# A change to a kernel

A Trainium2 kernel in raw Bass. Each change is traced through the code before it is run; then its result is given, and at the end why.

## The inputs

From the reference program:

~~~python
D_MODEL = 1024
BATCH = 1
SEQ = 256
DEPTH = 1
MEM_LEN = 256
NORM_EPS = 1e-6
SSD_HEAD_DIM = 64
SSD_HEADS = D_MODEL // SSD_HEAD_DIM
SSD_INNER = SSD_HEADS * SSD_HEAD_DIM
SSD_GROUPS = 4
SSD_HEADS_PER_GROUP = SSD_HEADS // SSD_GROUPS
SSD_STATE = 128
SSD_CONV = 4
SSD_CHUNK = 128
SSD_CONV_CH = SSD_INNER + 2 * SSD_GROUPS * SSD_STATE
FOX_HEAD_DIM = 128
FOX_HEADS = D_MODEL // FOX_HEAD_DIM
FOX_INNER = FOX_HEADS * FOX_HEAD_DIM
Q_BLOCK = 128
N_BRANCH = 2
IN_SPLITS = (SSD_INNER, SSD_CONV_CH, SSD_HEADS, FOX_INNER, FOX_INNER, FOX_INNER, FOX_HEADS, N_BRANCH * D_MODEL)
IN_COLS = sum(IN_SPLITS)
X_HEADS = 4
X_HEAD_DIM = D_MODEL // X_HEADS
N_EXPERTS = 32
TOP_K = 4
D_EXPERT = D_MODEL
SWIGLU_ALPHA = 1.702
SWIGLU_LIMIT = 7.0
EXPERT_BLOCK = 128
kernel_name = 'hybrid_ssd_fox_moe_layer'
~~~

The reference program's inputs, by name, type and shape:

~~~text
x: float32 [1, 256, 1024]
mem: float32 [1, 256, 1024]
norm_mix_g: float32 [1, 1024]
w_in: float32 [1, 1024, 8216]
conv_w: float32 [1, 4, 2048]
conv_b: float32 [1, 2048]
dt_bias: float32 [1, 16]
a_log: float32 [1, 16]
d_skip: float32 [1, 16]
ssd_norm_g: float32 [1, 1024]
w_ssd_branch: float32 [1, 1024, 1024]
b_forget: float32 [1, 8]
w_fox_branch: float32 [1, 1024, 1024]
b_gates: float32 [1, 2, 1024]
w_out: float32 [1, 1024, 1024]
norm_cross_g: float32 [1, 1024]
norm_mem_g: float32 [1, 1024]
w_cross_q: float32 [1, 1024, 1024]
w_cross_kv: float32 [1, 1024, 2048]
w_cross_o: float32 [1, 1024, 1024]
norm_ffn_g: float32 [1, 1024]
w_router: float32 [1, 1024, 32]
b_router: float32 [1, 32]
w_expert_in: float32 [1, 32, 1024, 2048]
b_expert_in: float32 [1, 32, 2048]
w_expert_out: float32 [1, 32, 1024, 1024]
b_expert_out: float32 [1, 32, 1024]
norm_final_g: float32 [1024]
~~~

## The kernel

This version passes the check below. Parts that the changes do not touch are left out, as marked.

~~~python
from contextlib import ExitStack
import numpy as np
import concourse.bass as bass
from concourse import mybir
D = 1024
S = 256
P = 128
KT = D // P
TB = S // P
SSD_H, SSD_P = 16, 64
SSD_G = 4
FOX_H = 8
# ... lines 13 to 15 left out
SLOTS = 64
# ... lines 17 to 32 left out
def layer_program(nc, x, mem, norm_mix_g, w_in, conv_w, conv_b, dt_bias, a_log, d_skip, ssd_norm_g,
# ... lines 34 to 41 left out
    def add(name, w, col0, *numbers):
# ... lines 43 to 67 left out
    SPLIT = {"u": 0, "yssd": 4, "mu": 8, "merged": 12, "u2": 16}
# ... lines 69 to 72 left out
    PJ = 3
    with ExitStack() as ctx:
        def sb(name, shape, dt=f32):
            return ctx.enter_context(nc.sbuf_tensor(name, shape, dt))
        def sem(name):
            return ctx.enter_context(nc.semaphore(name))
        PAGE = 2048
        arena = sb("arena", [P, 25 * PAGE])
        arena_at = nc.sbuf_base - 4 * 25 * PAGE
        def page(n, count=PAGE, at=0):
            return arena[:, n * PAGE + at:n * PAGE + at + count]
# ... lines 84 to 87 left out
        xin = tiles(page(0), TB)
# ... lines 89 to 107 left out
        raw_w = [w_raw[:, j, :, :] for j in range(2)]
        w_hi = rounded("w_hi", 12, [P, 4, KT, P])
        w_lo = rounded("w_lo", 10, [P, 4, KT, P])
        splits = {}
        for name, first in (("A", 16), ("B", 18), ("C", 8)):
            splits[name] = [rounded(f"{name}_{part}", first + j, [P, KT, S]) for j, part in enumerate(("hi", "lo"))]
        A_, B_, C_ = splits["A"], splits["B"], splits["C"]
        muT = tiles(page(20), KT)
        sq = tiles(page(21), KT)
        hT = tiles(page(22), KT)
        xtok = tiles(page(22), TB)
        uT = tiles(page(23), KT)
        def w_at(at, n):
            return page(12, n, at)
        xgs, xgT, glu, sig, lin, actT, ys = (w_at(512 * j, 512) for j in range(7))
        sgT, sg = w_at(3584, 256), w_at(3840, 256)
        outsb = tiles(page(1), TB)
# ... lines 125 to 132 left out
        prow = late[:, 1024:1152]
        prow2 = late[0:16, 1152:1280]
        raw, sp, af = (tiles(late[:, at:at + 48], TB) for at in (1280, 1328, 1376))
        dt = tiles(late[:, 1424:1456], TB)
        alog, dall = late[:, 1456:1472], late[:, 1472:1488]
        dsk, bdf = late[:, 1488:1496], late[:, 1496:1520]
        W_AT = (0, 2, 4, 6, 8, 10, 14, 16, 18, 20, 23)
        prow3 = late[0:2, 1536:2048]
        b1raw = tiles(page(1), 2)
        gfin = sb("gfin", [P, D])[:, :]
        b1p = sb("b1p", [P, 2, 512], f32r)
        halves = sb("halves", [P, P])
        selb = sb("selb", [P, P], f32r)
        pe1x = sb("pe1x", [P, NI])
        ident = sb("ident", [P, P])
        tri = sb("tri", [P, 384])
        c_d = sb("c_d", [P, 1])
# ... lines 150 to 155 stand in the diff
        st = sb("st", [P, TB])
        gst = sb("gst", [P, TB, SSD_G])
        mx = sb("mx", [P, 2, 2])
        warm = st[:, 0:1]
        rsum = sb("rsum", [P, 2, 2])
        rinv = sb("rinv", [P, 2, 2])
# ... lines 162 to 170 left out
        def table(n, rows=P):
            at = [next(table_at) for _ in range(n)][0]
# ... lines 173 to 188 left out
        further = slice(NE, NI)
        sel = wrt[:, 0:4, :].rearrange("p k n -> p (k n)")
        i8 = sb("i8", [P, TB, 8], u32)
        smal = sb("smal", [P, TB, 4])
        ec = sb("ec", [NE, 8])
        meta = sb("meta", [1, NI + 1], i32)
# ... lines 195 to 207 stand in the diff
        squared = sem("squared")
        sq_summed = sem("sq_summed")
        ms_psum, ms_root, st_ready, ms_rows, normed, normed_tiles = (sem("ms_psum"), sem("ms_root"), sem("st_ready"),
                                                       sem("ms_rows"), sem("normed"), sem("normed_tiles"))
# ... lines 212 to 228 left out
        x_psum, x_max, x_exp, x_norm = sem("x_psum"), sem("x_max"), sem("x_exp"), sem("x_norm")
        xpt_psum, xpt_copied, xo_psum, ox_hi, ox_lo = (sem("xpt_psum"), sem("xpt_copied"),
# ... lines 231 to 238 stand in the diff
        table_ready, item_psum, item_ready, meta_ready = (
            sem("table_ready"), sem("item_psum"), sem("item_ready"), sem("meta_ready"))
# ... lines 241 to 249 left out
        xg_psum, xg_copied, xgt_psum, xgt_ready = (sem("xg_psum"), sem("xg_copied"),
                                                   sem("xgt_psum"), sem("xgt_ready"))
# ... lines 252 to 258 stand in the diff
            last = CHUNKS * (NE - 2)
            if n < last:
# ... lines 261 to 297 left out
        def _(sp_):
            for half in range(2):
                cols = slice(512 * half, 512 * (half + 1))
                sp_.dma_start(xin[:, :, cols], x[0][:, cols].rearrange("(b p) d -> p b d", p=P)).then_inc(ld_xs[half], 16)
            def load(u):
                if u >= 2:
                    sp_.wait_ge(w_lo_ready, 2 * (u - 1))
                sp_.dma_start(raw_w[u % 2], units[u][2].rearrange("(k p) n -> p k n", p=P)).then_inc(w_loaded[u % 2], 16)
            def piece(m, k):
                n, h, cols = m // 2, m % 2, slice(PAGE * k, PAGE * (k + 1))
# ... lines 308 to 313 stand in the diff
            sp_.dma_start(bdf[:, 0:16], dt_bias[0].partition_broadcast(P)).then_inc(ld_small, 16)
# ... lines 315 to 321 stand in the diff
                if u == unit("fox", 1):
                    sp_.wait_ge(f_psum, FOX_H)
                    for g in range(4):
                        sp_.dma_start(b1raw[32 * g:32 * (g + 1), :, :], b_ein[0].rearrange("e (b j) -> e b j", b=2)).then_inc(ld_b1, 16)
            sp_.wait_ge(a_lo_ready, SPLIT["merged"] + 4)
            sp_.wait_ge(b1_ready, 2)
            ahead = [(0, 0), (0, 1), (1, 0), (1, 1), (2, 0), (2, 1), (10, 0), (10, 1)]
            for u in range(unit("out", 3), unit("cv", 1)):
                load(u)
                if ahead:
                    if ahead[0] == (10, 0):
                        sp_.wait_ge(a_lo_ready, SPLIT["u2"] + 4)
                    piece(*ahead.pop(0))
            load(unit("cv", 1))
            sp_.wait_ge(w_done, 2 * unit("cq", 3) + 2)
# ... lines 337 to 353 left out
            sp_.wait_ge(w_done, 2 * (NU - 1))
            piece(5, 0)
            sp_.wait_ge(w_done, 2 * NU)
# ... lines 357 to 359 left out
            sp_.wait_ge(ms_psum, 2)
            piece(9, 1)
            sp_.dma_start(gfin, norm_final_g.partition_broadcast(P)).then_inc(ld_g, 16)
            owner = {e_slot(m // 2, m % 2): m for m in range(11)}
            for n in range(CHUNKS, CHUNKS * NE):
                for h in range(2):
# ... lines 366 to 378 left out
                    if n >= PIECES:
                        for k in range(2):
                            cols = slice(PAGE * k, PAGE * (k + 1))
                            sp_.dma_start(e_half(n, h)[:, cols], e_source(n, h)[:, cols]).then_inc(last_loaded[n - PIECES][2 * h + k], 16)
# ... lines 383 to 396 left out
                    for s in range(CHUNKS):
                        whole(sp_, e, s, s)
# ... lines 399 to 405 stand in the diff
        def _(pool):
            done = [0]
# ... lines 408 to 411 left out
            nc.gpsimd.memset(ident[:, :], 0.0).then_inc(pool_chain, 1)
# ... lines 413 to 416 left out
            nc.gpsimd.affine_select(out=ident[:, :], in_=ident[:, :], compare_op=ALU.not_equal, fill=1.0,
                                    base=0, pattern=[[-1, P]], channel_multiplier=1).then_inc(consts, 1)
            nc.gpsimd.memset(c_d[:, :], 1.0 / D).then_inc(consts, 1)
            nc.gpsimd.memset(eps[:, :], EPS).then_inc(consts, 1)
            for at in (0, 256):
                nc.gpsimd.affine_select(out=tri[:, at:at + P], in_=tri[:, at:at + P], compare_op=ALU.is_ge,
                                        fill=0.0, base=0, pattern=[[1, P]], channel_multiplier=-1).then_inc(consts, 1)
                nc.gpsimd.affine_select(out=fmask[:, at:at + P], in_=fmask[:, at:at + P], compare_op=ALU.is_ge,
                                        fill=MASKED, base=0, pattern=[[-1, P]], channel_multiplier=1).then_inc(consts, 1)
            nc.gpsimd.memset(c_g[:, :], 1.0 / 256).then_inc(consts, 1)
            nc.gpsimd.memset(c_s[:, :], -float(SLOTS)).then_inc(consts, 1)
            link(nc.gpsimd.iota(iotai[:, :, :], pattern=[[0, 2], [1, NI]], base=0, channel_multiplier=0))
            nc.gpsimd.tensor_copy(iota[:, :, :], iotai[:, :, :]).then_inc(consts, 1)
            link(nc.gpsimd.iota(rowi[:, :], pattern=[[0, 1]], base=0, channel_multiplier=1))
            nc.gpsimd.tensor_copy(rowf[:, :], rowi[:, :]).then_inc(consts, 1)
            nc.gpsimd.memset(xb[:, :, 0:4], 0.0).then_inc(consts, 1)
            pool.wait_ge(consts, 12)
            link(nc.gpsimd.memset(halves[:, :], 0.0))
            for h in range(2):
                rows = slice(64 * h, 64 * (h + 1))
                link(nc.gpsimd.memset(halves[rows, rows], 1.0))
            nc.gpsimd.tensor_scalar(islot[:, :, :], iota[:, :, :], -NO_SLOT, None, ALU.add).then_inc(pool_chain, 1)
            for b in range(2):
                nc.gpsimd.tensor_scalar(ifurther[:, b, :], iota[0:NE, 0, :], float(b - NE), None, ALU.add).then_inc(pool_chain, 1)
            for b in range(MAX_EXTRA):
# ... lines 442 to 453 stand in the diff
                                    ALU.mult).then_inc(wrt_ready, 1)
            pool.wait_ge(cb_ready, SSD_G)
            def group_squares(g):
                pool.wait_ge(gsq, 2 * g + 2)
                nc.gpsimd.tensor_tensor(sq[:, 2 * g, :], sq[:, 2 * g, :], sq[:, 2 * g + 1, :], ALU.add).then_inc(gsq_summed, 1)
            for h in range(SSD_H):
# ... lines 460 to 462 left out
                nc.gpsimd.tensor_tensor(dm[h % 4], dm[h % 4], cbm[:, h // 4, :], ALU.mult).then_inc(s_mt, 1)
            group_squares(3)
            for n in range(2):
# ... lines 466 to 468 left out
                nc.gpsimd.tensor_tensor(sq[:, 0, :], sq[:, 0, :], sq[:, 1, :], ALU.add).then_inc(sq_summed, 1)
            pool.wait_ge(w_done, 2 * NU)
# ... lines 471 to 473 left out
        def _(pe):
            mm = nc.tensor.matmul
            idn = ident[:, :]
            def transposes(src, n):
# ... lines 478 to 483 stand in the diff
                        for tb in range(TB):
                            at = (c % 2) * S + tb * P
                            last = nc.tensor.transpose(ps[:, 4 + j, at:at + P], src[:, tb, c * P:(c + 1) * P], idn)
                    last.then_inc(tr_psum, 1)
            def mean_squares(squares, count, summed=0):
                for c in range(KT):
# ... lines 490 to 493 left out
                    elif c % 2 == 0:
                        pe.wait_ge(squares, count + c // 2 + 1)
# ... lines 496 to 498 left out
                last.then_inc(ms_psum, 1)
            def inverse_rows(n):
                pe.wait_ge(st_ready, n + 1)
                for tb in range(TB):
                    last = mm(ps[:, 3, tb * P:(tb + 1) * P], st[:, tb:tb + 1].to_broadcast([P, P]), idn,
                              start=True, stop=True)
                last.then_inc(ms_rows, 1)
            def project(name, n, act, ready=None, between=None):
                u = unit(name, n)
                a_hi, a_lo = act
                if u >= PJ:
                    on_act, count = drained(u - PJ)
                    pe.wait_ge(act_drained if on_act else dve_drained, count)
                def tile_ready(k):
                    if ready and k % ready[2] == 0:
                        pe.wait_ge(ready[0], ready[1] + k // ready[2] + 1)
                for j in range(2):
                    o = ps[:, u % PJ, j * 256:(j + 1) * 256]
                    if name in BY_TOKEN:
                        pe.wait_ge(w_lo_ready, 2 * u + 2)
                        slots, rows = slice(2 * (u % 2), 2 * (u % 2) + 2), slice(j * P, (j + 1) * P)
                        for k in range(KT):
                            wh, wl = w_hi[:, slots, k, :], w_lo[:, slots, k, :]
                            mm(o, a_hi[:, k, rows], wh, start=(k == 0), stop=False)
                            mm(o, a_hi[:, k, rows], wl, start=False, stop=False)
                            last = mm(o, a_lo[:, k, rows], wh, start=False, stop=(k == KT - 1))
                    else:
                        pe.wait_ge(w_lo_ready, 2 * u + j + 1)
                        s = (2 * u + j) % 4
                        for k in range(KT):
                            if j == 0:
                                tile_ready(k)
                            mm(o, w_hi[:, s, k, :], a_hi[:, k, :], start=(k == 0), stop=False)
                            mm(o, w_hi[:, s, k, :], a_lo[:, k, :], start=False, stop=False)
                            last = mm(o, w_lo[:, s, k, :], a_hi[:, k, :], start=False, stop=(k == KT - 1))
                        if j == 0:
                            last.then_inc(w_done, 1)
                            if between:
                                between()
# ... lines 538 to 552 stand in the diff
                project("xbc", n, A_)
            project("xbc", 4, A_)
            pe.wait_ge(normed, 1)
# ... lines 556 to 562 stand in the diff
                for k in range(KT):
                    last = mm(ps[:, 5, 32 * tb:32 * tb + 24], uT[:, k, tb * P:(tb + 1) * P], wdf[:, k, :],
                              start=(k == 0), stop=(k == KT - 1))
            last.then_inc(df_psum, 1)
            project("z", 0, A_)
            project("z", 1, A_)
            pe.wait_ge(df_raw, 1)
            for j in range(4):
                tb, half = j // 2, j % 2
                pe.wait_ge(xc_ready, 4 * (half + 1))
# ... lines 573 to 577 left out
            pe.wait_ge(consts, 11)
# ... lines 579 to 617 left out
            on_act, count = drained(unit("k", 3))
# ... lines 619 to 632 left out
            for g in range(SSD_G):
                for tb in range(TB):
                    at = (g % 2) * S + tb * P
# ... lines 636 to 674 left out
            for h in range(X_H + 1):
# ... lines 676 to 687 left out
                if h >= 1:
                    pe.wait_ge(x_norm, 2 * h)
                    for m in range(TB):
                        for b in range(TB):
                            at = m * S + b * P
# ... lines 693 to 736 left out
            def keep_clock(bank, n):
                for _ in range(n):
                    mm(ps[:, bank, 0:S], idn, tri[:, 0:S], start=True, stop=True)
            project("co", 3, A_)
            pair(2)
            pe.wait_ge(dve_drained, drained(unit("co", 3))[1])
            logits(3).then_inc(lg_psum, 1)
# ... lines 744 to 750 stand in the diff
            mm(ps[:, 0, NE:2 * NE], tri[:, 0:P], msk[:, 1, :], start=False, stop=True).then_inc(pos_psum, 1)
            mm(ps[0:NE, 3, 0:1], msk[:, 0, :], tri[:, P:P + 1], start=True, stop=False)
            mm(ps[0:NE, 3, 0:1], msk[:, 1, :], tri[:, P:P + 1], start=False, stop=True).then_inc(cnt_psum, 1)
            keep_clock(2, 1)
# ... lines 755 to 777 left out
            def gather(i1):
                pe.wait_ge(sel_ready, 2 * i1)
                for tb in range(TB):
                    for half in range(2):
                        last = mm(ps[64 * half:64 * (half + 1), 2, :], sel[:, 64 * tb:64 * (tb + 1)],
# ... lines 783 to 791 stand in the diff
                    for half in range(2):
                        rows = slice(64 * half, 64 * (half + 1))
                        last = mm(ps[:, 4 + 2 * tb + half, :], sgT[rows, tb * P:(tb + 1) * P], ys[rows, :],
# ... lines 795 to 798 left out
            def bias(b):
                mm(ps[:, b, :], selb[:, :], b1p[:, b, :], start=True, stop=False, skip_group_check=True)
# ... lines 801 to 816 stand in the diff
                        for c in range(2):
                            for b in range(2):
                                for half in range(2):
                                    columns = w[:, 2048 * c + b * DE:2048 * c + (b + 1) * DE].rearrange("p (q a m) -> p q a m", a=2, m=4)
                                    last = mm(ps[64 * half:64 * (half + 1), b, :], xg_cols[:, 2 * h + c, s, :],
# ... lines 822 to 861 left out
            def out_pass(cols, bank, w, h, c):
                for half in range(2):
                    at = D * c + 512 * half
# ... lines 865 to 925 left out
            first = looped // 5
# ... lines 927 to 951 left out
        def _(act):
            A = nc.scalar.activation
# ... lines 954 to 957 left out
                act.wait_ge(act_chain, done[0])
            def squares(n, src):
# ... lines 960 to 966 stand in the diff
                if n < 2:
                    A(st[:, :], smal[:, :, 2], ACT.Sqrt, scale=1.0 / D, bias=eps[:, :]).then_inc(ms_root, 1)
                else:
                    A(st[:, :], ps[:, 3, 508:508 + TB], ACT.Sqrt, bias=eps[:, :]).then_inc(ms_root, 1)
# ... lines 971 to 986 stand in the diff
                    A(xc[:, c, :], xc[:, c, :], ACT.Silu, bias=prm[:, CB + c:CB + c + 1]).then_inc(xc_ready, 1)
            def step(name, n):
                split_weights(unit(name, n) + 1)
                drain(name, n)
            def drain(name, n):
# ... lines 992 to 994 left out
                act.wait_ge(w_done, 2 * u + 2)
                bank = ps[:, u % PJ, :]
# ... lines 997 to 1003 left out
                elif name == "cq":
                    ins = A(qx[:, 2 * n:2 * n + 2, :], two, ACT.Copy, scale=X_SCALE)
                else:
                    for j in range(2):
                        c = 2 * n + j
# ... lines 1009 to 1032 stand in the diff
                if n == 1:
                    act.wait_ge(ld_mem, 16)
                    act.wait_ge(ms_root, 1)
                    squares(1, memin)
# ... lines 1037 to 1042 stand in the diff
                    silu(n - 2)
            split_weights(unit("z", 1))
# ... lines 1045 to 1059 left out
            for n, (first, last, to) in enumerate(((0, 4, head_sums[:, 0:4, :]), (4, SSD_H, head_sums[:, 4:SSD_H, :]),
                                                   (SSD_H, SSD_H + FOX_H, fox_sums))):
                act.dma_start(to, sums[first:last, :].partition_broadcast(P)).then_inc(sums_in[n], 16)
            drain("z", 3)
            for h in range(SSD_H + 3):
# ... lines 1065 to 1069 left out
                if h >= 3 and h % 2 == 1:
                    c = (h - 3) // 2
                    act.wait_ge(gated, c + 1)
                    A(sq[:, c, :], zs[:, c, :], ACT.Square).then_inc(gsq, 1)
            def exps(h):
                act.wait_ge(f_score, 4 * h + 4)
                t = ft[h % 2]
                A(t[:, 0:P], t[:, 0:P], ACT.Exp, bias=mx[:, h % 2, 0:1], accum_out=rsum[:, h % 2, 0:1]).then_inc(f_exp, 1)
                A(t[:, P:384], t[:, P:384], ACT.Exp, bias=mx[:, h % 2, 1:2], accum_out=rsum[:, h % 2, 1:2]).then_inc(f_exp, 1)
# ... lines 1079 to 1122 left out
            def pair_square(name, n):
                act.wait_ge(dve_drained, drained(unit(name, n))[1])
                A(sq[:, 2 * n:2 * n + 2, :], hT[:, 2 * n:2 * n + 2, :], ACT.Square).then_inc(squared, 1)
# ... lines 1126 to 1137 left out
            for h in range(X_H + 1):
                y = h - 1
                if h < X_H:
# ... lines 1141 to 1143 left out
                    for b in range(TB):
                        A(xp[h % 2][:, S * b:S * (b + 1)], ps[:, 6 + h % 2, S * b:S * (b + 1)], ACT.Exp,
                          bias=mx[:, h % 2, b:b + 1], accum_out=rsum[:, h % 2, b:b + 1]).then_inc(x_exp, 1)
                if h >= 1:
# ... lines 1148 to 1150 left out
                    A(xPT, ps[:, 3, :], ACT.Copy).then_inc(xpt_copied, 1)
                if h < X_H:
                    step("cv", h)
                if h >= 1:
                    act.wait_ge(xo_psum, y + 1)
                    A(A_[0][:, 2 * y:2 * y + 2, :].rearrange("p a b -> p (a b)"), ps[:, 4 + y % 2, :], ACT.Copy).then_inc(ox_hi, 1)
# ... lines 1157 to 1162 left out
            def tokens(tb):
                for half in range(2):
                    act.wait_ge(tok_psum, 2 * half + 2)
                    A(xtok[:, tb, 512 * half:512 * (half + 1)], ps[:, 4 + 2 * tb + half, :], ACT.Copy,
                      scale=st[:, tb:tb + 1]).then_inc(tok_ready, 1)
            act.wait_ge(st_ready, 4)
            tokens(0)
            tokens(1)
            act.wait_ge(top_ready, 1)
            for tb in range(TB):
                A(em[:, tb, :], lg[:, tb, :], ACT.Exp, bias=smal[:, tb, 0:1]).then_inc(ex_ready, 1)
# ... lines 1174 to 1180 stand in the diff
                act.wait_ge(glu_ready, i + 1)
                A(sig, glu, ACT.Sigmoid, scale=ALPHA).then_inc(sig_ready, 1)
            def gates(i):
                act.wait_ge(sgt_psum, i + 1)
                A(sgT, ps[:, 3, 0:S], ACT.Copy).then_inc(sgt_ready, 1)
            def acts(i, to=actT):
                act.wait_ge(at_psum, i + 1)
                A(to, ps[:, 0, :], ACT.Copy).then_inc(at_ready, 1)
            def result(i, bank=3):
                act.wait_ge(y_psum, i + 1)
                A(ys, ps[:, bank, :], ACT.Copy).then_inc(y_ready, 1)
# ... lines 1192 to 1200 left out
            A(posT[:, :], ps[0:NE, 3, 0:S], ACT.Copy).then_inc(ptr_ready, 1)
            A(gtT[:, :], ps[0:NE, 3, S:2 * S], ACT.Copy).then_inc(ptr_ready, 1)
# ... lines 1203 to 1206 left out
            A(meta[0:1, 0:NI], ps[0:1, 3, 384:384 + NI], ACT.Copy).then_inc(item_ready, 1)
# ... lines 1208 to 1219 left out
            with act.If(n_items > NE):
                gathered_copy(NE + 1)
                with act.Fori(NE, n_items) as i:
                    item(i)
                A(warm, eps[:, :], ACT.Sqrt)
            for tb in range(TB):
                act.wait_ge(acc_done, tb + 1)
                A(outsb[:, tb, :], ps[:, 4 + 2 * tb:6 + 2 * tb, :].rearrange("p a b -> p (a b)"), ACT.Square,
# ... lines 1228 to 1233 stand in the diff
            done = [0]
            def link(ins):
# ... lines 1236 to 1241 left out
            def split_act(name, src, dst, j):
                dve.wait_ge(a_hi_ready, SPLIT[name] + j + 1)
                pair = slice(2 * j, 2 * j + 2)
                V_.tensor_tensor(dst[1][:, pair, :], src[:, pair, :], dst[0][:, pair, :].bitcast(f32),
                                 ALU.subtract).then_inc(a_lo_ready, 1)
            def apply_norm(n, src, dst, gain, name=None, pair=None):
# ... lines 1248 to 1257 stand in the diff
                if name:
                    dve.wait_ge(normed, n + 1)
# ... lines 1260 to 1270 stand in the diff
                for j in range(2):
                    split_tile(u, j)
            def split_tile(u, j):
                p = 2 * u + j
                dve.wait_ge(w_hi_ready, p + 1)
                V_.tensor_tensor(w_lo[:, p % 4, :, :], raw_w[u % 2][:, :, j * P:(j + 1) * P],
                                 w_hi[:, p % 4, :, :].bitcast(f32), ALU.subtract).then_inc(w_lo_ready, 1)
            def step(name, n):
                split_weights(unit(name, n) + 1)
                drain(name, n)
            def drain(name, n):
# ... lines 1282 to 1284 left out
                dve.wait_ge(w_done, 2 * u + 2)
                bank = ps[:, u % PJ, :]
# ... lines 1287 to 1298 left out
                elif name == "fox":
                    link(V_.tensor_tensor(mtmp[:, pair, :], two, gate[:, 8 + 2 * n:10 + 2 * n, :], ALU.mult))
                    ins = V_.tensor_tensor(merged[:, pair, :], merged[:, pair, :], mtmp[:, pair, :], ALU.add)
                else:
                    ins = V_.tensor_tensor(hT[:, pair, :], hT[:, pair, :], two, ALU.add)
                ins.then_inc(dve_drained, 1)
# ... lines 1305 to 1318 stand in the diff
                    for c in pair:
# ... lines 1320 to 1331 left out
            for n in range(8):
                if n == 4:
# ... lines 1334 to 1339 stand in the diff
            step("z", 0)
            conv(7)
            apply_norm(1, muT, muT, G_MEM)
# ... lines 1343 to 1356 left out
            for j in range(4):
                tb, half = j // 2, j % 2
                dve.wait_ge(xdt_psum, j + 1)
                V_.tensor_tensor(xdt[:, tb, 512 * half:512 * (half + 1)].rearrange("p (h e) -> p h e", e=64),
                                 ps[:, 4 + j, :].rearrange("p (h e) -> p h e", e=64),
                                 dt[:, tb, 8 * half:8 * half + 8].unsqueeze(2).to_broadcast([P, 8, 64]),
                                 ALU.mult).then_inc(xdt_ready, 1)
# ... lines 1364 to 1367 left out
            for g in range(SSD_G):
                dve.wait_ge(cb_psum, g + 1)
                V_.tensor_tensor(cbm[:, g, :], ps[:, 4 + g, 0:384], tri[:, :], ALU.mult).then_inc(cb_ready, 1)
            step("z", 3)
            dve.wait_ge(cum_ready, 2)
            dve.wait_ge(dsk_ready, 2)
# ... lines 1374 to 1494 left out
            for h in range(X_H + 1):
                if h < X_H:
# ... lines 1497 to 1501 left out
                    for b in range(TB):
                        t = xp[h % 2][:, S * b:S * (b + 1)]
                        V_.tensor_scalar(t, t, rinv[:, h % 2, b:b + 1], None, ALU.mult).then_inc(x_norm, 1)
# ... lines 1505 to 1514 left out
            dve.wait_ge(lg_psum, 1)
# ... lines 1516 to 1528 left out
            V_.tensor_scalar(smal[:, :, 0], v8[:, :, 0], -1.0, None, ALU.mult).then_inc(top_ready, 1)
            last.then_inc(msk_ready, 1)
            def selection(i, i1):
                for tb in range(TB):
                    V_.tensor_scalar(sel[:, 64 * tb:64 * (tb + 1)], islot[:, 0, :], ipos[:, tb, bass.ds(i, 1)], None,
                                     ALU.is_equal).then_inc(sel_ready, 1)
# ... lines 1535 to 1541 stand in the diff
                                 ALU.mult).then_inc(xgt_ready, 1)
            dve.wait_ge(pos_psum, 1)
            dve.wait_ge(msk_ready, 1)
            V_.scalar_tensor_tensor(out=posm, in0=msk[:, :, :], scalar=-(NO_SLOT + 1.0),
                                    in1=ps[:, 0, 0:2 * NE].rearrange("p (a b) -> p a b", a=2),
                                    op0=ALU.mult, op1=ALU.add).then_inc(posm_ready, 1)
            dve.wait_ge(posm_ready, 1)
            selection(0, 1)
            bias_row(0)
            dve.wait_ge(cnt_psum, 1)
# ... lines 1552 to 1558 stand in the diff
            V_.tensor_copy(ec[:, 3:4], ps[0:NE, 3, 0:1])
            link(V_.tensor_tensor(ec[:, 2:3], ps[0:NE, 3, 0:1], ec[:, 1:2], ALU.subtract))
            link(V_.tensor_scalar(pe2[:, :], ifurther[:, 0, :], ec[:, 3:4], None, ALU.is_lt))
            link(V_.scalar_tensor_tensor(out=pe2[:, :], in0=ifurther[:, 0, :], scalar=ec[:, 2:3], in1=pe2[:, :],
                                         op0=ALU.is_ge, op1=ALU.mult))
            V_.scalar_tensor_tensor(out=pb2[:, :], in0=ifurther[:, 1, :], scalar=ec[:, 2:3], in1=pe2[:, :],
                                    op0=ALU.subtract, op1=ALU.mult)
            V_.tensor_tensor(pe1[:, :], pe2[:, :], ident[0:NE, 0:NI], ALU.add).then_inc(table_ready, 1)
# ... lines 1567 to 1569 left out
            dve.wait_ge(ex_ready, 2)
# ... lines 1571 to 1581 left out
            def item(i):
                dve.wait_ge(xg_psum, i + 1)
                selection(i + 1, i + 2)
                for tb in range(TB):
                    V_.tensor_scalar(sg[:, P * tb:P * (tb + 1)], islot[:, :, :].rearrange("p a b -> p (a b)"),
                                     ipos[:, tb, bass.ds(i, 1)], igate[:, tb, bass.ds(i, 1)],
                                     ALU.is_equal, ALU.mult).then_inc(sg_ready, 1)
# ... lines 1589 to 1592 left out
                V_.scalar_tensor_tensor(out=lin, in0=lin, scalar=1.0, in1=glu, op0=ALU.add, op1=ALU.mult).then_inc(dve_chain, 1)
                dve.wait_ge(dve_chain, 2 * i + (done[0] + 2))
                dve.wait_ge(sig_ready, i + 1)
                V_.tensor_tensor(lin, lin, sig, ALU.mult).then_inc(act_ready, 1)
# ... lines 1597 to 1601 left out
            with dve.Fori(TABLES_AT + 1, NE - 1) as i:
                item(i)
                gathered_columns(i + 2)
            item(NE - 1)
            with dve.If(n_items > NE):
                gathered_columns(NE + 1)
                with dve.Fori(NE, n_items) as i:
# ... lines 1609 to 1619 stand in the diff
INPUTS = ["x", "mem", "norm_mix_g", "w_in", "conv_w", "conv_b", "dt_bias", "a_log", "d_skip", "ssd_norm_g",
          "w_ssd_branch", "b_forget", "w_fox_branch", "b_gates", "w_out", "norm_cross_g", "norm_mem_g",
          "w_cross_q", "w_cross_kv", "w_cross_o", "norm_ffn_g", "w_router", "b_router", "w_expert_in",
# ... lines 1623 to 1636 left out
~~~

## The check

Each version is built for the chip and then run in the instruction-level simulator with its race detector on. The run must end, and the outputs must be finite and agree with the reference within bounds. A version can fail by a data race, a semaphore race, a deadlock, NaN or inf, wrong values, a read of memory that it has not written, or a refusal by the build. The simulator fills memory that was never written with NaN and refuses most reads of bytes that still belong to an earlier tile.

## Change 1, to the kernel above

~~~diff
--- before.py
+++ after.py
@@ -150,6 +150,7 @@
         c_s = sb("c_s", [P, P])
         eps = sb("eps", [P, 1])
         prm = sb("prm", [P, 144])
+        gmix = sb("gmix", [P, KT])[:, :]
         brt = sb("brt", [P, NE])
         wrt = sb("wrt", [P, KT, NE])
         actok = sb("actok", [P, TB, 24])
@@ -195,13 +196,13 @@
         ps = ctx.enter_context(nc.psum_tensor("ps", [P, 8, 512], f32))
         CW, CB, G_MIX, G_CROSS, G_MEM, G_FFN, G_SSD, B_GATE = 0, 64, 80, 88, 96, 104, 112, 120
         ld_xs = [sem("ld_x0"), sem("ld_x1")]
-        ld_mem, ld_prm, ld_small = sem("ld_mem"), sem("ld_prm"), sem("ld_small")
+        ld_mem, ld_mix, ld_prm, ld_small = sem("ld_mem"), sem("ld_mix"), sem("ld_prm"), sem("ld_small")
         w_loaded = [sem("w_loaded0"), sem("w_loaded1")]
         w_hi_ready, w_lo_ready = sem("w_hi_ready"), sem("w_lo_ready")
         w_done = sem("w_done")
         a_hi_ready, a_lo_ready = sem("a_hi_ready"), sem("a_lo_ready")
         act_drained, dve_drained = sem("act_drained"), sem("dve_drained")
-        consts, ld_skip, dsk_ready = sem("consts"), sem("ld_skip"), sem("dsk_ready")
+        consts, dsk_ready = sem("consts"), sem("dsk_ready")
         pool_chain, dve_chain, act_chain = sem("pool_chain"), sem("dve_chain"), sem("act_chain")
         prm_psum, prm_ready = sem("prm_psum"), sem("prm_ready")
         tr_psum, tr_copied, tr_squared = sem("tr_psum"), sem("tr_copied"), sem("tr_squared")
@@ -231,8 +232,8 @@
                                                        sem("xo_psum"), sem("ox_hi"), sem("ox_lo"))
         tok_psum, tok_ready = sem("tok_psum"), sem("tok_ready")
         wrt_ready, pos_psum, gt_ready = sem("wrt_ready"), sem("pos_psum"), sem("gt_ready")
-        lg_psum, lg_ready, top_ready, ex_ready, msk_ready = (
-            sem("lg_psum"), sem("lg_ready"), sem("top_ready"), sem("ex_ready"), sem("msk_ready"))
+        lg_psum, x_summed, top_ready, ex_ready, msk_ready = (
+            sem("lg_psum"), sem("x_summed"), sem("top_ready"), sem("ex_ready"), sem("msk_ready"))
         cnt_psum, extra_ready, off_psum, posm_ready, ptr_psum, ptr_ready = (
             sem("cnt_psum"), sem("extra_ready"), sem("off_psum"), sem("posm_ready"),
             sem("ptr_psum"), sem("ptr_ready"))
@@ -252,7 +253,7 @@
         sgt_psum, sgt_ready, at_psum, at_ready = (sem("sgt_psum"), sem("sgt_ready"),
                                                   sem("at_psum"), sem("at_ready"))
         y_psum, y_ready = sem("y_psum"), sem("y_ready")
-        f_inverse = sem("f_inverse")
+        f_inverse, f_ahead = sem("f_inverse"), sem("f_ahead")
         acc_done, f_sq, f_root, out_ready, stored = (sem("acc_done"), sem("f_sq"), sem("f_root"),
                                                      sem("out_ready"), sem("stored"))
         def e_at(n):
@@ -308,6 +309,16 @@
                 sp_.dma_start(e_half(n, h)[:, cols], e_source(n, h)[:, cols]).then_inc(e_loaded[e_slot(n, h)], 16)
             load(0)
             load(1)
+            for at, src in ((CW, conv_w[0].rearrange("k (c p) -> (k c) p", p=P)),
+                            (CB, conv_b[0].rearrange("(c p) -> c p", p=P)),
+                            (G_MIX, norm_mix_g[0].rearrange("(c p) -> c p", p=P)),
+                            (G_CROSS, norm_cross_g[0].rearrange("(c p) -> c p", p=P)),
+                            (G_MEM, norm_mem_g[0].rearrange("(c p) -> c p", p=P)),
+                            (G_FFN, norm_ffn_g[0].rearrange("(c p) -> c p", p=P)),
+                            (G_SSD, ssd_norm_g[0].rearrange("(c p) -> c p", p=P))):
+                sp_.dma_start(prow[at:at + src.shape[0], :], src).then_inc(ld_prm, 16)
+            sp_.dma_start(prow2[:, :], b_gates[0].rearrange("b (c p) -> (b c) p", p=P)).then_inc(ld_prm, 16)
+            sp_.dma_start(prow3[:, :], norm_ffn_g[0].rearrange("(r p) -> r p", p=512)).then_inc(ld_prm, 16)
             sp_.dma_start(memin, mem[0].rearrange("(b p) d -> p b d", p=P)).then_inc(ld_mem, 16)
             sp_.dma_start(wdf[:, :, 0:16], win[:, C_DT:C_DT + 16].rearrange("(k p) n -> p k n", p=P)).then_inc(ld_small, 16)
             sp_.dma_start(wdf[:, :, 16:24], win[:, C_F:C_F + 8].rearrange("(k p) n -> p k n", p=P)).then_inc(ld_small, 16)
@@ -315,7 +326,7 @@
             sp_.dma_start(bdf[:, 16:24], b_forget[0].partition_broadcast(P)).then_inc(ld_small, 16)
             sp_.dma_start(alog[:, :], a_log[0].partition_broadcast(P)).then_inc(ld_small, 16)
             sp_.dma_start(brt[:, :], b_router[0].partition_broadcast(P)).then_inc(ld_small, 16)
-            sp_.dma_start(dall[:, :], d_skip[0].partition_broadcast(P)).then_inc(ld_skip, 16)
+            sp_.dma_start(dall[:, :], d_skip[0].partition_broadcast(P)).then_inc(ld_small, 16)
             sp_.dma_start(wrt[:, :, :], w_router[0].rearrange("(k p) n -> p k n", p=P)).then_inc(ld_small, 16)
             for u in range(2, unit("out", 3)):
                 load(u)
@@ -399,7 +410,7 @@
             for tb in range(TB):
                 for half in range(2):
                     cols = slice(512 * half, 512 * (half + 1))
-                    sp_.wait_ge(out_ready, 2 * tb + half + 1)
+                    sp_.wait_ge(out_ready, 4 if tb else half + 1)
                     sp_.dma_start(out[0, tb * P:(tb + 1) * P, cols], outsb[:, tb, cols]).then_inc(stored, 16)
             sp_.wait_ge(stored, 16 * 2 * TB)
         @block.gpsimd
@@ -442,12 +453,11 @@
                 nc.gpsimd.memset(fulls[:, b:b + 1], float(SLOTS * (b + 1))).then_inc(pool_chain, 1)
             done[0] += 3 + MAX_EXTRA
             pool.wait_ge(pool_chain, done[0])
-            pool.wait_ge(ld_skip, 16)
+            pool.wait_ge(ld_small, 16 * 8)
             for j in range(2):
                 rows = slice(64 * j, 64 * (j + 1))
                 nc.gpsimd.tensor_copy(dsk[rows, :], dall[rows, j:SSD_H:2]).then_inc(dsk_ready, 1)
                 pool.wait_ge(dsk_ready, j + 1)
-            pool.wait_ge(ld_small, 16 * 7)
             pool.wait_ge(prm_ready, 1)
             nc.gpsimd.tensor_tensor(wrt[:, :, :], wrt[:, :, :],
                                     prm[:, G_FFN:G_FFN + KT].unsqueeze(2).to_broadcast([P, KT, NE]),
@@ -478,6 +488,8 @@
                 for j in range(4):
                     if n:
                         pe.wait_ge(tr_copied, 4 * (n - 1) + j + 1)
+                        if j == 3:
+                            pe.wait_ge(prm_ready, 1)
                     elif j % 2 == 0:
                         pe.wait_ge(ld_xs[j // 2], 16)
                     for c in (2 * j, 2 * j + 1):
@@ -538,15 +550,14 @@
                 last.then_inc(w_done, 2 if name in BY_TOKEN else 1)
             pe.wait_ge(consts, 2)
             transposes(xin, 0)
+            inverse_rows(0)
+            project("xbc", 0, A_, (a_lo_ready, SPLIT["u"], 2))
             pe.wait_ge(ld_prm, 16 * 9)
-            nc.tensor.transpose(ps[:, 0, 0:120], prow[0:120, :], ident[0:120, 0:120])
-            nc.tensor.transpose(ps[:, 0, 120:136], prow2[:, :], ident[0:16, 0:16])
+            nc.tensor.transpose(ps[:, 7, 0:120], prow[0:120, :], ident[0:120, 0:120])
+            nc.tensor.transpose(ps[:, 7, 120:136], prow2[:, :], ident[0:16, 0:16])
             for c in range(4):
-                last = nc.tensor.transpose(ps[:, 0, 136 + 2 * c:138 + 2 * c], prow3[:, c:512:4], ident[0:2, 0:2])
+                last = nc.tensor.transpose(ps[:, 7, 136 + 2 * c:138 + 2 * c], prow3[:, c:512:4], ident[0:2, 0:2])
             last.then_inc(prm_psum, 1)
-            inverse_rows(0)
-            pe.wait_ge(prm_ready, 1)
-            project("xbc", 0, A_, (a_lo_ready, SPLIT["u"], 2))
             pe.wait_ge(ld_mem, 16)
             transposes(memin, 1)
             for n in range(1, 4):
@@ -556,7 +567,7 @@
             inverse_rows(1)
             for n in range(5, 8):
                 project("xbc", n, A_)
-            pe.wait_ge(ld_small, 16 * 7)
+            pe.wait_ge(ld_small, 16 * 8)
             pe.wait_ge(normed, 1)
             pe.wait_ge(tr_copied, 8)
             for tb in range(TB):
@@ -744,7 +755,7 @@
             mean_squares(squared, 4, 2)
             for c in range(4, 8):
                 by_token(c)
-            keep_clock(2, 3)
+            keep_clock(2, 1)
             pe.wait_ge(msk_ready, 1)
             mm(ps[:, 0, 0:NE], tri[:, 0:P], msk[:, 0, :], start=True, stop=True)
             mm(ps[:, 0, NE:2 * NE], tri[:, P:2 * P], msk[:, 0, :], start=True, stop=False)
@@ -783,9 +794,11 @@
                                   xtok[:, tb, 512 * half:512 * (half + 1)], start=(tb == 0), stop=(tb == TB - 1))
                 last.then_inc(xg_psum, 1)
             def gathered_transposes(i1):
-                pe.wait_ge(xg_copied, i1)
+                pe.wait_ge(xg_copied, i1 + 1)
                 for m in range(4):
                     last = nc.tensor.transpose(ps[:, 2, m * P:(m + 1) * P], xgs[:, m:512:4], idn)
+                    if m == 1 and type(i1) is int and i1 == 1:
+                        last.then_inc(xgt_psum, 1)
                 last.then_inc(xgt_psum, 1)
             def scatter(each=None):
                 for tb in range(TB):
@@ -801,16 +814,18 @@
             pe.wait_ge(tok_ready, 4)
             gather(1)
             offsets()
-            keep_clock(1, 1)
-            gathered_transposes(1)
             pe.wait_ge(b1_ready, 2)
             pe.wait_ge(selb_ready, 1)
             for b in range(2):
                 bias(b)
+            gathered_transposes(1)
             def weights_in(i, parts):
-                pe.wait_ge(xgt_ready, i + 1)
+                first = type(i) is int and i == 0
+                pe.wait_ge(xgt_ready, i + (1 if first else 2))
                 for s in range(2):
                     for h in range(2):
+                        if first and (s, h) == (0, 1):
+                            pe.wait_ge(xgt_ready, 2)
                         w, loaded = parts[2 * s + h]
                         if loaded:
                             pe.wait_ge(*loaded)
@@ -960,7 +975,7 @@
                 for tb in range(TB):
                     A(page(21, D, D * tb), src[:, tb, :], ACT.Square, accum_out=smal[:, tb, 2:3]).then_inc(tr_squared, 1)
             def root(n):
-                act.wait_ge(*((tr_squared, 2 * n + 2) if n < 2 else (ms_psum, n - 1)))
+                act.wait_ge(*((x_summed, 1), (tr_squared, 6), (ms_psum, 1), (ms_psum, 2))[n])
                 if n:
                     act.wait_ge(st_ready, n)
                     act.wait_ge(ms_rows, n)
@@ -971,16 +986,20 @@
             def split_weights(u):
                 if u == NU:
                     return
+                for j in range(2):
+                    split_tile(u, j)
+            def split_tile(u, j):
+                p = 2 * u + j
                 act.wait_ge(w_loaded[u % 2], 16 * (u // 2 + 1))
-                for j in range(2):
-                    p = 2 * u + j
-                    if p >= 4:
-                        act.wait_ge(w_done, p - 3)
-                    A(w_hi[:, p % 4, :, :], raw_w[u % 2][:, :, j * P:(j + 1) * P], ACT.Copy).then_inc(w_hi_ready, 1)
+                if p >= 4:
+                    act.wait_ge(w_done, p - 3)
+                A(w_hi[:, p % 4, :, :], raw_w[u % 2][:, :, j * P:(j + 1) * P], ACT.Copy).then_inc(w_hi_ready, 1)
             def split_act(name, src, dst, ready, count, step):
                 for j in range(4):
-                    act.wait_ge(ready, count + step * (j + 1))
-                    A(dst[0][:, 2 * j:2 * j + 2, :], src[:, 2 * j:2 * j + 2, :], ACT.Copy).then_inc(a_hi_ready, 1)
+                    split_pair(name, src, dst, ready, count, step, j)
+            def split_pair(name, src, dst, ready, count, step, j):
+                act.wait_ge(ready, count + step * (j + 1))
+                A(dst[0][:, 2 * j:2 * j + 2, :], src[:, 2 * j:2 * j + 2, :], ACT.Copy).then_inc(a_hi_ready, 1)
             def silu(n):
                 for c in (2 * n, 2 * n + 1):
                     act.wait_ge(conved, c + 1)
@@ -1009,24 +1028,21 @@
                         ins = A(gate[:, c, :], bank[:, j * S:(j + 1) * S], ACT.Identity,
                                 bias=prm[:, B_GATE + c:B_GATE + c + 1])
                 ins.then_inc(act_drained, 1)
-            for at, src in ((CW, conv_w[0].rearrange("k (c p) -> (k c) p", p=P)),
-                            (CB, conv_b[0].rearrange("(c p) -> c p", p=P)),
-                            (G_MIX, norm_mix_g[0].rearrange("(c p) -> c p", p=P)),
-                            (G_CROSS, norm_cross_g[0].rearrange("(c p) -> c p", p=P)),
-                            (G_MEM, norm_mem_g[0].rearrange("(c p) -> c p", p=P)),
-                            (G_FFN, norm_ffn_g[0].rearrange("(c p) -> c p", p=P)),
-                            (G_SSD, ssd_norm_g[0].rearrange("(c p) -> c p", p=P))):
-                act.dma_start(prow[at:at + src.shape[0], :], src).then_inc(ld_prm, 16)
-            act.dma_start(prow2[:, :], b_gates[0].rearrange("b (c p) -> (b c) p", p=P)).then_inc(ld_prm, 16)
-            act.dma_start(prow3[:, :], norm_ffn_g[0].rearrange("(r p) -> r p", p=512)).then_inc(ld_prm, 16)
+            act.dma_start(gmix, norm_mix_g[0].rearrange("(c p) -> p c", p=P), allow_slow_non_contiguous=True).then_inc(ld_mix, 16)
             act.wait_ge(consts, 3)
             A(warm, eps[:, :], ACT.Sqrt)
             for half in range(2):
                 act.wait_ge(ld_xs[half], 16)
-            squares(0, xin)
+                cols = slice(512 * half, 512 * (half + 1))
+                for tb in range(TB):
+                    A(page(21, 512, D * tb + 512 * half), xin[:, tb, cols], ACT.Square,
+                      accum_out=smal[:, tb, 2 + half:3 + half]).then_inc(tr_squared, 1)
             root(0)
-            split_weights(0)
-            split_act("u", uT, A_, normed_tiles, 0, 1)
+            split_tile(0, 0)
+            split_pair("u", uT, A_, normed_tiles, 0, 1, 0)
+            split_tile(0, 1)
+            for j in range(1, 4):
+                split_pair("u", uT, A_, normed_tiles, 0, 1, j)
             act.wait_ge(consts, 12)
             for n in range(8):
                 step("xbc", n)
@@ -1037,6 +1053,8 @@
                 if n == 3:
                     root(1)
                 act.wait_ge(act_drained, n + 1)
+                if n == 0:
+                    act.wait_ge(prm_ready, 1)
                 for c in (2 * n, 2 * n + 1):
                     A(xc[:, c, :], xb[:, c, 1:1 + S], ACT.Copy, scale=prm[:, CW + c:CW + c + 1]).then_inc(conv_begun, 1)
                 if n >= 2:
@@ -1174,7 +1192,8 @@
             def gathered_copy(i1):
                 act.wait_ge(xg_psum, i1)
                 A(xgs, ps[:, 2, :], ACT.Copy).then_inc(xg_copied, 1)
-            gathered_copy(1)
+            act.wait_ge(xg_psum, 1)
+            A(xgs[:, 0:S], ps[:, 2, 0:S], ACT.Copy).then_inc(xg_copied, 1)
             act.wait_ge(meta_ready, 1)
             n_items = act.value_load(meta[0:1, NI:NI + 1], min_val=NE, max_val=MAX_ITEMS)
             def sigmoid(i):
@@ -1228,6 +1247,9 @@
                   accum_out=smal[:, tb, 2:3]).then_inc(f_sq, 1)
                 act.wait_ge(f_sq, tb + 1)
                 A(smal[:, tb, 3:4], smal[:, tb, 2:3], ACT.Sqrt, scale=1.0 / D, bias=eps[:, :]).then_inc(f_root, 1)
+            act.wait_ge(f_inverse, 2)
+            act.wait_ge(f_ahead, 1)
+            A(outsb[:, 1, 0:512], xgs, ACT.Copy, scale=smal[:, 1, 1:2]).then_inc(out_ready, 1)
         @block.vector
         def _(dve):
             V_ = nc.vector
@@ -1248,10 +1270,13 @@
                 dve.wait_ge(ms_rows, n + 1)
                 for c in range(KT):
                     ins = V_.scalar_tensor_tensor(out=dst[:, c, :], in0=src[:, c, :],
-                                                  scalar=prm[:, gain + c:gain + c + 1], in1=ps[:, 3, 0:S],
+                                                  scalar=gmix[:, c:c + 1] if gain is None else prm[:, gain + c:gain + c + 1],
+                                                  in1=ps[:, 3, 0:S],
                                                   op0=ALU.mult, op1=ALU.mult)
                     if name and c % 2 == 1 and c < KT - 1:
                         ins.then_inc(normed_tiles, 1)
+                        if c == 1 and n == 0:
+                            split_tile(0, 0)
                         if c >= 3:
                             split_act(name, dst, pair, c // 2 - 1)
                 ins.then_inc(normed, 1)
@@ -1260,11 +1285,14 @@
                     V_.engine_nop().then_inc(normed_tiles, 1)
                     split_act(name, dst, pair, 2)
                     split_act(name, dst, pair, 3)
-                    split_tile(0, 1)
+                    if n == 0:
+                        split_tile(0, 1)
             def copies(n, dst):
                 for j in range(4):
-                    dve.wait_ge(tr_psum, 4 * n + j + 1)
-                    V_.tensor_copy(dst[:, 2 * j:2 * j + 2, :].rearrange("p a b -> p (a b)"), ps[:, 4 + j, :]).then_inc(tr_copied, 1)
+                    copy_pair(n, dst, j)
+            def copy_pair(n, dst, j):
+                dve.wait_ge(tr_psum, 4 * n + j + 1)
+                V_.tensor_copy(dst[:, 2 * j:2 * j + 2, :].rearrange("p a b -> p (a b)"), ps[:, 4 + j, :]).then_inc(tr_copied, 1)
             def split_weights(u):
                 if u == NU:
                     return
@@ -1305,14 +1333,15 @@
                 if name == "fox":
                     dve.wait_ge(dve_drained, drained(u)[1])
                     V_.engine_nop().then_inc(merge_made, 1)
-            copies(0, hT)
+            for j in range(3):
+                copy_pair(0, hT, j)
+            dve.wait_ge(tr_squared, 4)
+            V_.tensor_tensor(smal[:, :, 2], smal[:, :, 2], smal[:, :, 3], ALU.add).then_inc(x_summed, 1)
             inverse(0)
-            dve.wait_ge(prm_psum, 1)
-            V_.tensor_copy(prm[:, :], ps[:, 0, 0:144]).then_inc(prm_ready, 1)
-            dve.wait_ge(prm_ready, 1)
+            copy_pair(0, hT, 3)
+            dve.wait_ge(ld_mix, 16)
             dve.wait_ge(tr_copied, 4)
-            split_tile(0, 0)
-            apply_norm(0, hT, uT, G_MIX, "u", A_)
+            apply_norm(0, hT, uT, None, "u", A_)
             def conv(n):
                 pair = (2 * n, 2 * n + 1)
                 for tap in range(1, 4):
@@ -1334,6 +1363,8 @@
                     inverse(1)
                 step("xbc", n)
                 if n == 0:
+                    dve.wait_ge(prm_psum, 1)
+                    V_.tensor_copy(prm[:, :], ps[:, 7, 0:144]).then_inc(prm_ready, 1)
                     copies(1, muT)
                 else:
                     conv(n - 1)
@@ -1535,7 +1566,7 @@
             def bias_row(i):
                 V_.tensor_scalar(selb[:, :], halves[:, :], pe1x[:, bass.ds(i, 1)], None, ALU.mult).then_inc(selb_ready, 1)
             def gathered_columns(i1):
-                dve.wait_ge(xgt_psum, i1)
+                dve.wait_ge(xgt_psum, i1 + 1)
                 V_.tensor_tensor(xgT.rearrange("p (m a j) -> p m a j", m=4, a=2),
                                  ps[:, 2, :].rearrange("p (m a j) -> p m a j", m=4, a=2),
                                  prm[:, 136:144].rearrange("p (m a) -> p m a", m=4).unsqueeze(3).to_broadcast([P, 4, 2, SLOTS]),
@@ -1552,7 +1583,14 @@
             link(V_.tensor_copy(ec[:, 0:1], ps[0:NE, 3, 0:1]))
             V_.scalar_tensor_tensor(out=ec[:, 4:4 + MAX_EXTRA], in0=fulls[:, :], scalar=ec[:, 0:1], in1=tri[0:NE, P:P + MAX_EXTRA],
                                     op0=ALU.is_lt, op1=ALU.mult, accum_out=ec[:, 1:2]).then_inc(extra_ready, 1)
-            gathered_columns(1)
+            dve.wait_ge(xg_psum, 1)
+            V_.tensor_copy(xgs[:, S:2 * S], ps[:, 2, S:2 * S]).then_inc(xg_copied, 1)
+            for q in range(2):
+                dve.wait_ge(xgt_psum, q + 1)
+                V_.tensor_tensor(xgT[:, q * S:(q + 1) * S].rearrange("p (m a j) -> p m a j", m=2, a=2),
+                                 ps[:, 2, q * S:(q + 1) * S].rearrange("p (m a j) -> p m a j", m=2, a=2),
+                                 prm[:, 136 + 4 * q:140 + 4 * q].rearrange("p (m a) -> p m a", m=2).unsqueeze(3).to_broadcast([P, 2, 2, SLOTS]),
+                                 ALU.mult).then_inc(xgt_ready, 1)
             dve.wait_ge(extra_ready, 1)
             dve.wait_ge(off_psum, 1)
             V_.tensor_scalar(meta[0:1, NI:NI + 1], ps[0:1, 3, 1:2], float(NE), None, ALU.add).then_inc(meta_ready, 1)
@@ -1609,11 +1647,13 @@
                     item(i)
                     gathered_columns(i + 2)
             dve.wait_ge(ld_g, 16)
+            dve.wait_ge(acc_done, 2)
+            V_.tensor_tensor(xgs, ps[:, 6, :], gfin[:, 0:512], ALU.mult).then_inc(f_ahead, 1)
             for tb in range(TB):
                 dve.wait_ge(f_root, tb + 1)
                 V_.reciprocal(smal[:, tb, 1:2], smal[:, tb, 3:4]).then_inc(f_inverse, 1)
                 dve.wait_ge(f_inverse, tb + 1)
-                for half in range(2):
+                for half in range(tb, 2):
                     cols = slice(512 * half, 512 * (half + 1))
                     V_.scalar_tensor_tensor(out=outsb[:, tb, cols], in0=ps[:, 4 + 2 * tb + half, :], scalar=smal[:, tb, 1:2],
                                             in1=gfin[:, cols], op0=ALU.mult, op1=ALU.mult).then_inc(out_ready, 1)
~~~

### Trace

1. Hunks in order.
- New SBUF `gmix` [P, 8]; semaphores `ld_mix`, `x_summed`, `f_ahead` added, `ld_skip`, `lg_ready` removed.
- The nine `ld_prm` DMAs move from ACT to SP; `dall` now counts on `ld_small`.
- Store waits: `out_ready` 1, 2, 4, 4.
- Pool and PE wait `ld_small` at 16*8.
- PE: `prm_ready` wait at n=1, j=3; parameter transposes move from bank 0 to bank 7, after `project("xbc", 0)`; `keep_clock` 3 to 1; `gathered_transposes` waits `xg_copied` i1+1, extra `xgt_psum` increment; bias before transposes; `weights_in` waits shifted.
- ACT: `root` waits; split helpers; `gmix` DMA; squares by half into `smal[:, tb, 2+half]`; `prm_ready` wait; first gathered copy halved, bank 2; final ACT write of `outsb[:, 1, 0:512]`.
- DVE: `gmix` scalar; `split_tile` moved; `x_summed` add; `prm` copy from bank 7; other half of the gathered copy, bank 2; halved `xgT` product; early product from bank 6 into `xgs`.

2. `ld_small` and `ld_prm`. Increments: `wdf` twice, `bdf` twice, `alog`, `brt`, `dall`, `wrt`: 8 DMAs, 128, and both printed waits use the full 16*8. `ld_prm`: 7+1+1 = 9 DMAs, waited at 16*9. Any other `ld_small` waiter would lie in left-out lines. Counts agree.

3. Input norm. Four Squares give `tr_squared` 4; DVE waits 4, adds columns 2 and 3, increments `x_summed`; `root(0)` waits it. `squares(1, memin)` adds two, total 6, matching `(tr_squared, 6)`. Could `squares(1)` overwrite `smal[:, :, 2]` too early? It follows `act.wait_ge(ms_root, 1)`, which follows the add through `x_summed`. The square outputs cover page 21 columns 0, 1024, 512, 1536, each 512 wide, disjoint. `gmix` is written by the ACT DMA and read after `dve.wait_ge(ld_mix, 16)`; its layout `(c p) -> p c` gives column c per chunk, equal to the transposed `G_MIX` rows.

4. Startup deadlock? ACT: root(0), split_tile(0,0), pair 0 (`normed_tiles` 1), split_tile(0,1), pairs 1–3. DVE: `normed_tiles` 1 at c=1, then split_tile(0,0) needs `w_hi_ready` 1, which ACT gives after root(0), whose `x_summed` DVE has raised earlier. c=3 needs `a_hi_ready` 1, from pair 0; c=5 needs 2, from pair 1 on `normed_tiles` 2. `split_tile(0, 1)` at the end raises `w_lo_ready` to 2 for project j=1. PE `inverse_rows(0)` needs `inverse(0)`, which comes before `copy_pair(0, hT, 3)`. No cycle. The `n == 0` guard on `split_tile(0, 1)` matters only for named calls with other n; none is printed.

5. Bank 7. Transposes n=0, j=3 write `ps[:, 7]`; `copy_pair(0, hT, 3)` reads it. Do the parameter transposes overwrite it early? They follow `project("xbc", 0)`, whose waits on `a_lo_ready` follow `dve.wait_ge(tr_copied, 4)`. Ordered. The `memin` transposes into bank 7 wait `prm_ready` 1, raised by the DVE copy of `ps[:, 7, 0:144]`. That copy comes after `step("xbc", 0)`, which needs only unit 1's high weights, and before `copies(1, muT)`. ACT's first `prm` read has the new wait; DVE `conv(0)` body is left out. Bank 0 is free for unit 0, bank 3 is not a project bank (PJ=3).

6. Semaphore counts for the gather. `xg_copied`: first item gives 2 (ACT half, DVE half), wait i1+1 = 2; later item i1 reaches i1+1. `xgt_psum`: 2 after the first, `gathered_columns(i1)` waits i1+1. `xgt_ready`: 1, 2 for item 0, then i+2. All consistent. For item 0, (s,h)=(0,0) uses `xg_cols[:, 0:2]`, waiting 1; the definition of `xg_cols` is left out.

7. Bank 2, first conflict: are the two half copies ordered?
- ACT: `act.wait_ge(xg_psum, 1)` then `A(xgs[:, 0:S], ps[:, 2, 0:S], ACT.Copy)`.
- DVE: `dve.wait_ge(xg_psum, 1)` then `V_.tensor_copy(xgs[:, S:2 * S], ps[:, 2, S:2 * S])`.
Both read bank 2 on all 128 partitions, released by the same increment. ACT's earlier waits are `top_ready`; DVE has not yet waited `ex_ready` and waits nothing from the ACT copy; ACT's next wait, `meta_ready`, comes after its copy. The Trainium skill, page "PSUM — Partial Sum Buffer", states that a ScalarE read and a VectorE read of one bank and quadrant collide, also at disjoint columns. Nothing orders the two reads: a bank conflict.

8. Bank 2, second conflict: PE writes against a DVE read. In `gathered_transposes(1)`, m = 0..3 write columns 0–127, 128–255, 256–383, 384–511 of bank 2. After m=1, `xgt_psum` becomes 1. DVE q=0 waits 1 and reads `ps[:, 2, 0:256]` while m=2 and m=3, with no wait before them, write columns 256–511 of the same bank on all quadrants. By the same page, a TensorE write and a VectorE read on one bank and quadrant collide whatever the columns. No line holds m=2 behind the DVE product, so this pair is unordered too. The write-after-read against the copies themselves is closed by `xg_copied` 2.

9. Final stage, bank 6. DVE: `dve.wait_ge(acc_done, 2)` then reads `ps[:, 6, :]`. ACT at tb=1: `act.wait_ge(acc_done, 2)` then Square over `ps[:, 6:8, :]`. DVE's read precedes its `f_root` waits, and ACT waits `f_ahead` only after the loop. A third unordered pair on one bank, here ACT/DVE. The rest is sound: ACT's write of `outsb[:, 1, 0:512]` follows `f_sq` 2 and `f_inverse` 2. `out_ready`: DVE gives 1, 2 for tb=0; `f_inverse` 2 comes from a later instruction on DVE's queue; then DVE and ACT give 3 and 4, and tb=1 stores wait the total 4. Arithmetic (ps·gfin)·rinv matches up to rounding.

10. Remaining places. Bias matmuls into banks 0 and 1 now precede the transposes and no longer stand behind `xg_copied`; DVE's read of bank 0 for `posm` precedes `selection(0, 1)`, which `gather(1)` waits through `sel_ready` 2, so that read is finished. `keep_clock` changes only timing. `gmix` adds 32 bytes per partition; semaphores grow by one. The `gmix` DMA has 4-byte runs, 1024 descriptors over 16 engines, far under the limit.

11. Weighing. Counts, startup order and bank 7 close. Three pairs on one PSUM bank lack any ordering: ACT and DVE reading bank 2 (step 7, met first), the PE transposes writing bank 2 while DVE reads it (step 8, a write against a read), and ACT with DVE on bank 6 (step 9). The lack of ordering holds on every schedule. The accesses in steps 7 and 8 touch disjoint columns and steps 7 and 9 are reads only, so a pass remains possible only if the detector judged by bytes. The forecast is a data race by PSUM bank conflict, first on bank 2.

Verdict before the run: it fails with a data race (chance of passing: 10 in 100).

### Result

The version failed with a data race.

~~~text
PsumBankConflict: PSUM bank conflict (core 0): Activation READ(ps) and the earlier DVE READ(ps) both use PSUM bank 2, partitions 0-31, and nothing orders them: the earlier instruction is DVE instruction #462 and engine Activation is only synchronized with DVE instructions through #458.
Prior Instruction I-7505 : DVE TensorCopy wait:S[xg_psum]>=1 out=[dt.float32@arena_set+24832:[[51200, 128], [1, 256]]] in=[dt.float32@ps_set+1280:[[4096, 128], [1, 256]]]  update:S[xg_copied]++1
Current Instruction I-6541 : ACT Activation wait:S[xg_psum]>=1 out=[dt.float32@arena_set+24576:[[51200, 128], [1, 256]]] in=[dt.float32@ps_set+1024:[[4096, 128], [1, 256]], 0, 1, 0] func=ActivationFunctionType.Copy  update:S[xg_copied]++1
~~~

## Trying a fix

Step 7 found this fault: ps offsets 1280 (DVE #462) and 1024 (Activation) are columns 256 and 0 of bank 2. Activation knows DVE only through #458. The patch orders this pair, and the like pairs of steps 8 and 9.

~~~diff
--- before.py
+++ after.py
@@ -1244,4 +1244,6 @@
             for tb in range(TB):
                 act.wait_ge(acc_done, tb + 1)
+                if tb:
+                    act.wait_ge(f_ahead, 1)
                 A(outsb[:, tb, :], ps[:, 4 + 2 * tb:6 + 2 * tb, :].rearrange("p a b -> p (a b)"), ACT.Square,
                   accum_out=smal[:, tb, 2:3]).then_inc(f_sq, 1)
@@ -1585,7 +1587,8 @@
                                     op0=ALU.is_lt, op1=ALU.mult, accum_out=ec[:, 1:2]).then_inc(extra_ready, 1)
             dve.wait_ge(xg_psum, 1)
+            dve.wait_ge(xg_copied, 1)
             V_.tensor_copy(xgs[:, S:2 * S], ps[:, 2, S:2 * S]).then_inc(xg_copied, 1)
+            dve.wait_ge(xgt_psum, 2)
             for q in range(2):
-                dve.wait_ge(xgt_psum, q + 1)
                 V_.tensor_tensor(xgT[:, q * S:(q + 1) * S].rearrange("p (m a j) -> p m a j", m=2, a=2),
                                  ps[:, 2, q * S:(q + 1) * S].rearrange("p (m a j) -> p m a j", m=2, a=2),
~~~

DVE's copy now follows the Activation copy, its products follow all four transposes, and the second final Square follows the early product. No count changes, and none of the three new waits closes a cycle: the Activation copy needs only xg_psum, the transposes need xg_copied 2, and the early product needs ld_g and acc_done. The risk left is a later conflict in left-out lines that the first message hid. Chance of passing: 86 in 100.

The patched version passed the check.

The run confirms that the three waits together satisfy the check; no hunk was tested alone, and the version was not run on a chip. The patch cures the fault, since each of the three pairs on one bank now has an order. It gives up the overlap of the two half copies, that of DVE's first product with transposes m = 2, 3, and that of the early product with the second final Square. The `f_ahead` wait after ACT's loop is now redundant and could go. The increment at `m == 1` releases nothing by itself any more, but it still counts towards `xgt_psum` 2: it could go if that wait and those in `gathered_columns` were each lowered by one.

## Why change 1 failed

The deciding rule is in the Trainium skill, page "PSUM — Partial Sum Buffer": two engines on one bank and quadrant at once collide, reads against reads and disjoint columns included. Before the change ACT alone copied the bank, and DVE came to it only after `xgt_psum`, which followed `xg_copied`.

By that page a run on a chip would be harmed if the reads overlap: `PSUM_COLLISION`, status 1004, mostly wrong data read (not run).

The trace in hindsight. The forecast was right, and step 7 is the deciding step that holds. The message settles the doubt of step 11: the detector judges by bank, for reads and disjoint columns too.

The conflicts of steps 8 and 9 were not reported, the run stopping earlier. The patched version has neither: DVE's first product waits `xgt_psum` 2, and ACT waits `f_ahead` 1 before its second Square. No run shows either conflict by itself.

Left-out lines carry parts of steps 2 (other `ld_small` waiters), 4 (`inverse`), 5 (`conv`), 6 (`xg_cols`) and 7. For step 7 the body of DVE's `link`, used shortly before its copy, is not printed; the message confirms that nothing orders the pair.

To carry over. When a PSUM evacuation is split between ScalarE and VectorE, or a semaphore is raised partway through a run of PE writes, list the bank and quadrant of each access and find what orders each pair of accesses by different engines to the same bank and quadrant; disjoint columns and read-only access give no protection.
